# A change to a kernel

A Trainium2 kernel in raw Bass. Each change is traced through the code before it is run; then its result is given, and at the end why.

## The inputs

From the reference program:

~~~python
D_MODEL = 1024
BATCH = 1
SEQ = 512
DEPTH = 1
GRID_W = 64
CTX_LEN = 256
N_HEADS = 8
QK_NOPE_DIM = 64
QK_ROPE_DIM = 32
V_HEAD_DIM = 64
Q_LORA_RANK = 384
KV_LORA_RANK = 256
ROPE_THETA = 10000.0
CONV_DIM = 512
CONV_WIDTH = 3
D_FF = 2816
Q_BLOCK = 128
EPS = 1e-6
ATTN_DIM = N_HEADS * V_HEAD_DIM
KV_END = KV_LORA_RANK
KR_END = KV_END + QK_ROPE_DIM
Q_END = KR_END + Q_LORA_RANK
CX_END = Q_END + CONV_DIM
CB_END = CX_END + CONV_DIM
CC_END = CB_END + CONV_DIM
GA_END = CC_END + D_MODEL
GC_END = GA_END + D_MODEL
IN_COLS = GC_END
kernel_name = 'hybrid_mla_shortconv_convffn_dit_block'
_drawn_inputs = setup_inputs
def setup_inputs(seed: int = 0) -> dict:
    key = jax.random.key(seed)
    ks = jax.random.split(key, 24)
    L, D = DEPTH, D_MODEL
    def nrm(k, shape, fan_in, gain=1.0):
        return jax.random.normal(k, shape, jnp.float32) * (gain * fan_in ** -0.5)
    def norm_gain(k, shape):
        return 1.0 + 0.05 * jax.random.normal(k, shape, jnp.float32)
    def bias(k, shape):
        return 0.02 * jax.random.normal(k, shape, jnp.float32)
    return {
        'x': jax.random.normal(ks[0], (BATCH, SEQ, D), jnp.float32),
        'c': jax.random.normal(ks[1], (BATCH, D), jnp.float32),
        'ctx': jax.random.normal(ks[2], (BATCH, CTX_LEN, D), jnp.float32),
        'c_ctx': jax.random.normal(ks[3], (D,), jnp.float32),
        'w_ada': nrm(ks[4], (L, D, 6 * D), D, 0.5),
        'b_ada': bias(ks[5], (L, 6 * D)),
        'norm1_g': norm_gain(ks[6], (L, D)),
        'w_in': nrm(ks[7], (L, D, IN_COLS), D),
        'q_norm_g': norm_gain(ks[8], (L, Q_LORA_RANK)),
        'kv_norm_g': norm_gain(ks[9], (L, KV_LORA_RANK)),
        'w_uq': nrm(ks[10], (L, Q_LORA_RANK, N_HEADS * (QK_NOPE_DIM + QK_ROPE_DIM)), Q_LORA_RANK),
        'w_ukv': nrm(ks[11], (L, KV_LORA_RANK, N_HEADS * (QK_NOPE_DIM + V_HEAD_DIM)), KV_LORA_RANK),
        'conv_w': nrm(ks[12], (L, CONV_WIDTH, CONV_DIM), CONV_WIDTH),
        'conv_b': bias(ks[13], (L, CONV_DIM)),
        'w_attn_out': nrm(ks[14], (L, ATTN_DIM, D), ATTN_DIM),
        'w_conv_out': nrm(ks[15], (L, CONV_DIM, D), CONV_DIM),
        'w_o': nrm(ks[16], (L, D, D), D),
        'norm2_g': norm_gain(ks[17], (L, D)),
        'w_up': nrm(ks[18], (L, D, 2 * D_FF), D),
        'ffn_conv_w': nrm(ks[19], (L, CONV_WIDTH, 2 * D_FF), CONV_WIDTH),
        'ffn_conv_b': bias(ks[20], (L, 2 * D_FF)),
        'w_down': nrm(ks[21], (L, D_FF, D), D_FF),
        'final_g': norm_gain(ks[22], (D,)),
    }
def setup_inputs(seed=0):
    import zlib
    import numpy as np
    out = dict(_drawn_inputs(seed))
    spreads = {}
    factors = {'ctx': 8.0,
     'c_ctx': 4.159,
     'norm1_g': 3.045,
     'q_norm_g': 8.0,
     'kv_norm_g': 8.0,
     'w_uq': 4.16,
     'conv_b': 26.147,
     'norm2_g': 3.579,
     'ffn_conv_b': 8.0}
    for name, (base, spread) in spreads.items():
        noise = np.random.default_rng([zlib.crc32(name.encode()), seed]).standard_normal(out[name].shape)
        drawn = base * np.exp(spread * noise) if base else spread * noise
        out[name] = __import__('jax').numpy.asarray(drawn.astype(out[name].dtype))
    for name, factor in factors.items():
        out[name] = (out[name] * factor).astype(out[name].dtype)
    return out
~~~

## The kernel

This version passes the check below. Parts that the changes do not touch are left out, as marked.

~~~python
from contextlib import ExitStack
import numpy as np
import concourse.bass as bass
from concourse import mybir
F32 = mybir.dt.float32
F32R = mybir.dt.float32r
ACT = mybir.ActivationFunctionType
ALU = mybir.AluOpType
AX = mybir.AxisListType
P = 128
D = 1024
T = 512
C = 256
K = T + C
GRID_W = 64
HEADS = 8
NOPE, ROPE, VDIM = 64, 32, 64
QK = NOPE + ROPE
QR, KVR = 384, 256
CONV = 512
FF = 2816
EPS = 1e-6
THETA = 10000.0
KV_END = KVR
KR_END = KV_END + ROPE
Q_END = KR_END + QR
CX_END = Q_END + CONV
CB_END = CX_END + CONV
CC_END = CB_END + CONV
GA_END = CC_END + D
DT = D // P
QT, KVT, CT, FT = QR // P, KVR // P, CONV // P, FF // P
TT, CTT, KT = T // P, C // P, K // P
SCALE = float(QK) ** -0.5
SLOTS = 4
UNIT = 1024
BANK = 512
R_C, R_CC, R_BADA, R_N1, R_N2, R_FG = 0, 8, 16, 64, 72, 80
R_QG = 88
R_KVG = R_QG + QT
R_CB = R_KVG + KVT
R_CW = R_CB + CT
R_END0 = R_CW + 3 * CT
R_FW = P
R_FB = R_FW + 6 * FT
R_END = R_FB + 2 * FT
U_ADA = 0
U_Q = U_ADA + 2 * DT
U_KV = U_Q + QT
U_KR = U_KV + KVT
U_UQ = U_KR + 1
U_V = U_UQ + HEADS // 2
U_N = U_V + 1
U_CONV = U_N + 1
U_MERGE = U_CONV + 3 * CT
U_O = U_MERGE + 3 * DT
U_UP = U_O + DT
U_DOWN = U_UP + 2 * FT
U_ALL = U_DOWN + FT
CONV_SPLITS = (9, 13, 17, 21)
def build(nc, x, c, ctx, c_ctx, w_ada, b_ada, norm1_g, w_in, q_norm_g, kv_norm_g, w_uq, w_ukv, conv_w,
# ... lines 62 to 64 left out
    with stack:
        def sem(name):
            return stack.enter_context(nc.semaphore(name))
        def sb(name, shape, dt=F32, scope=stack):
            return scope.enter_context(nc.sbuf_tensor(name, shape, dt))
# ... lines 70 to 101 left out
        krot = sb("krot", [P, K], scope=cq)
# ... lines 103 to 106 left out
        ptlo = sb("ptlo", [P, KT, T], F32R, scope=att)
# ... lines 108 to 143 left out
        ps = stack.enter_context(nc.psum_tensor("ps", [P, 8, BANK], F32))
        def wide(bank):
            return ps[:, bank:bank + 2, :].rearrange("p b n -> p (b n)")[:, 0:K]
        raw_loaded = [sem(f"raw_loaded{s}") for s in range(SLOTS)]
        w_hi, w_lo, w_used = sem("w_hi"), sem("w_lo"), sem("w_used")
        S = {}
        def s(name):
            if name not in S:
                S[name] = sem(name)
            return S[name]
        def wait(e, semaphore, value):
            if not (isinstance(value, int) and value <= 0):
                e.wait_ge(semaphore, value)
        def col(t, at):
            return t[:, bass.ds(at, 1)] if not isinstance(at, int) else t[:, at:at + 1]
        def at1(t, i):
            if isinstance(i, int):
                return t[:, i, :]
            return t[:, bass.ds(i, 1), :].rearrange("p a n -> p (a n)")
        def rows_of(w, k0, k1, c0, n):
            cols = w[:, c0:c0 + n] if isinstance(c0, int) else w[:, bass.ds(c0, n)]
            return cols.rearrange("(k p) n -> p k n", p=P)[:, k0:k1, :]
        def load(sp, u, slot, pieces):
            wait(sp, w_lo, u - SLOTS + 1)
            if not isinstance(u, int):
                sp.sem_inc(s("load_turn"), 1)
            for dst, src in pieces:
                sp.dma_start(dst, src).then_inc(raw_loaded[slot], 16)
        def column_tile(slot, w, c0, kt=DT):
            view = raw[:, slot, 0:kt * P].rearrange("p (k n) -> p k n", n=P)
            h = kt // 2
            return [(view[:, 0:h, :], rows_of(w, 0, h, c0, P)), (view[:, h:kt, :], rows_of(w, h, kt, c0, P))]
        def merge_tile(slot, d):
            view = raw[:, slot, :].rearrange("p (k n) -> p k n", n=P)
            return [(view[:, 0:CT, :], rows_of(w_attn_out, 0, CT, d * P, P)),
                    (view[:, CT:2 * CT, :], rows_of(w_conv_out, 0, CT, d * P, P))]
        def down_tile(slot, k):
            r = w_down[k * P:(k + 1) * P, :] if isinstance(k, int) else w_down[bass.ds(k * P, P), :]
            return [(raw[:, slot, 0:512], r[:, 0:512]), (raw[:, slot, 512:1024], r[:, 512:1024])]
        def arrived(e, u, slot):
            e.wait_ge(raw_loaded[slot], 32 * ((u - slot) // SLOTS + 1) if isinstance(u, int) else (u - slot) * 8 + 32)
        def plain(t, slot, n=UNIT):
            return [t[:, slot, 0:n]]
        def headed_raw(slot, g):
            v = raw[:, slot, 0:g * QK].rearrange("p (g n) -> p g n", n=QK)
            r = v[:, :, NOPE:QK].rearrange("p g (a h j) -> p g a h j", a=2, h=2)
            return [v, r[:, :, :, 1, :], r[:, :, :, 0, :]]
        def headed(t, slot, g):
            v = t[:, slot, 0:g * P].rearrange("p (g n) -> p g n", n=P)
            r = v[:, :, QK:P].rearrange("p g (a h j) -> p g a h j", a=2, h=2)
            return [v[:, :, 0:QK], r[:, :, :, 0, :], r[:, :, :, 1, :]]
        def views(u, slot):
            if isinstance(u, int) and u == U_KR:
                return headed_raw(slot, DT), headed(whi, slot, DT), headed(wlo, slot, DT)
            if isinstance(u, int) and U_UQ <= u < U_UQ + 4:
                return headed_raw(slot, 2 * QT), headed(whi, slot, 2 * QT), headed(wlo, slot, 2 * QT)
            return plain(raw, slot), plain(whi, slot), plain(wlo, slot)
        def split_hi(act, u, slot):
            arrived(act, u, slot)
            wait(act, w_used, u - SLOTS + 1)
            rv, hv, _ = views(u, slot)
            for n, (r, h) in enumerate(zip(rv, hv)):
                ins = nc.scalar.activation(h, r, ACT.Copy)
            ins.then_inc(w_hi, 1)
        def split_lo(e, u, slot, engine=None):
            e.wait_ge(w_hi, u + 1)
            rv, hv, lv = views(u, slot)
            for r, h, l in zip(rv, hv, lv):
                ins = (engine or nc.gpsimd).tensor_tensor(out=l, in0=r, in1=h.bitcast(F32), op=ALU.subtract)
            ins.then_inc(w_lo, 1)
        def used(e, u):
            e.wait_ge(w_used, u + 1)
        def query_ready(e, h):
            if h % 2 == 0:
                e.wait_ge(s("q_ps"), h // 2 + 1)
            else:
                used(e, U_UQ + h // 2)
        def keys_ready(e, pair, part):
            if (pair, part) == (HEADS // 2 - 1, 1):
                used(e, U_N)
            else:
                e.wait_ge(s("k_ps"), 2 * pair + part + 1)
        flat = work[:].rearrange("p a n -> p (a n)")
        sqk = [flat[:, m * K:(m + 1) * K] for m in range(2)]
        def qval(h):
            return (work[:, 3, :], qtmp[:])[h % 2]
        def probs(g):
            if g % 3 < 2:
                return prob[:, g % 3, :]
            return flat[:, 2 * T:2 * T + K]
        kraw = flat[:, 2 * T + K:2 * T + 2 * K]
        def neg_max(g):
            return small[:, 14 + g % 4:15 + g % 4]
        def exp_sum(g, n=1):
            return small[:, 18 + g % 8:18 + g % 8 + n]
# ... lines 239 to 241 left out
        def neg_bias(g):
            return small[:, g % 4:g % 4 + 1]
        diag = work[:, 5, :]
        G = flat[:, 0:4 * P].rearrange("p (g n) -> p g n", n=P)
        def tile_of(t, slot, k, n=P):
            return t[:, slot, k * n:(k + 1) * n]
        def mm3(pe, o, l, r, start, stop):
            pe.matmul(o, l[0], r[0], start=start, stop=False)
            pe.matmul(o, l[0], r[1], start=False, stop=False)
            return pe.matmul(o, l[1], r[0], start=False, stop=stop)
        def project(pe, o, slot, hi, lo, kt=DT, k0=0, start=True, stop=True):
            for k in range(kt):
                last = mm3(pe, o, (tile_of(whi, slot, k0 + k), tile_of(wlo, slot, k0 + k)),
                           (hi[:, k, :], lo[:, k, :]), start and k == 0, stop and k == kt - 1)
            return last
        def x3_add(dve, d):
            dve.wait_ge(s("x3_sq"), d + 1)
            if d == 0:
                nc.vector.tensor_copy(work[:, 2, :], work[:, 0, :]).then_inc(s("x3_ssq"), 1)
            else:
                dve.wait_ge(s("x3_ssq"), d)
                nc.vector.tensor_tensor(out=work[:, 2, :], in0=work[:, 2, :], in1=work[:, d % 2, :], op=ALU.add).then_inc(s("x3_ssq"), 1)
        block = stack.enter_context(nc.Block())
        @block.sync
        def _(sp):
            def rows_to(g, r0, a, n):
                sp.dma_start(G[r0:r0 + n, g, :], a).then_inc(s("prm_loaded" if g == 0 else "prm_ffn_loaded"), 16)
# ... lines 269 to 295 left out
            for m in range(KVT):
                u = U_KV + m
                load(sp, u, u % SLOTS, column_tile(u % SLOTS, w_in, m * P))
            kr = raw[:, U_KR % SLOTS, 0:DT * QK].rearrange("p (k n) -> p k n", n=QK)
            load(sp, U_KR, U_KR % SLOTS, [(kr[:, k:k + 4, :], rows_of(w_in, k, k + 4, KR_END - QK, QK)) for k in (0, 4)])
            for m in range(4):
                slot = (U_UQ + m) % SLOTS
# ... lines 303 to 311 left out
            def load_ada2(n, k, g):
                wait(sp, s("ada2_used"), n - 1)
                if not isinstance(n, int):
                    sp.sem_inc(s("load_turn"), 1)
                rows = w_ada[k * P:(k + 1) * P, :] if isinstance(k, int) else w_ada[bass.ds(k * P, P), :]
                sp.dma_start(ada2[:, g % 2, :], rows[:, (2 + g) * D:(3 + g) * D]).then_inc(s(f"ada2_loaded{g % 2}"), 16)
# ... lines 318 to 326 left out
            def merge_loads(i):
                for n in range(12):
                    dd, what = n // 3, n % 3
                    d = 4 * i + dd
                    u = U_MERGE + 12 * i + n
                    slot = n % SLOTS
                    load(sp, u, slot, merge_tile(slot, d) if what == 2 else
                         column_tile(slot, w_in, (CC_END, GA_END)[what] + d * P))
                    load_ada2(4 + 12 * i + n, 1 + 3 * i + n // 4, n % 4)
# ... lines 336 to 388 left out
            def keys_split(h):
                pool.wait_ge(s("k_raw"), h // 2 * 2 + 2)
                wait(pool, s("s_ps"), TT * (h - 1))
                src = kraw[h % 2 * NOPE:(h % 2 + 1) * NOPE, :]
                if h > 0:
                    nc.gpsimd.tensor_scalar(khi[0:NOPE, h % 2, :], src, 1.0, None, ALU.mult).then_inc(s("k_hi"), 1)
                if h % 2 == 0:
                    pool.wait_ge(s("k_hi"), h + 1)
                    nc.gpsimd.tensor_tensor(out=klo[0:NOPE, 0, :], in0=src, in1=khi[0:NOPE, 0, :].bitcast(F32),
                                            op=ALU.subtract).then_inc(s("k_lo_even"), 1)
            def diagonals(h):
                pool.wait_ge(s("rsum"), h + 1)
                wait(pool, s("r_ps"), h)
                nc.gpsimd.tensor_tensor(out=diag.rearrange("p (t n) -> p t n", n=P), in0=ident[:].unsqueeze(1).to_broadcast([P, TT, P]),
                                        in1=inv_sum.unsqueeze(2).to_broadcast([P, TT, P]), op=ALU.mult).then_inc(s("diag"), 1)
            def output_lo(h):
                r = slice((h % 2) * VDIM, (h % 2 + 1) * VDIM)
                pool.wait_ge(s("o_hi"), h + 1)
                nc.gpsimd.tensor_tensor(out=qlo[r, h // 2 * 2, :], in0=work[r, 1, :], in1=qhi[r, h // 2 * 2, :].bitcast(F32),
                                        op=ALU.subtract).then_inc(s("o_lo"), 1)
# ... lines 409 to 451 left out
            def xT_copy(t):
                act.wait_ge(s("xT_ps"), t + 1)
                nc.scalar.activation(xnT[:, 4:8, t * P:(t + 1) * P], ps[:, 5 + 2 * (t % 2), :]
                                     .rearrange("p (k n) -> p k n", n=P), ACT.Copy).then_inc(s("xT_act"), 1)
# ... lines 456 to 480 left out
            def keys_raw(pair, part):
                lo, hi = ((0, T), (T, K))[part]
                keys_ready(act, pair, part)
                wait(act, s("k_lo_even"), pair)
                wait(act, s("k_lo_odd"), pair)
                nc.scalar.activation(kraw[:, lo:hi], ps[:, 6, 0:hi - lo], ACT.Copy).then_inc(s("k_raw"), 1)
# ... lines 487 to 528 left out
            def exps(g):
                act.wait_ge(s("nbias"), g + 1)
                wait(act, s("t_ps"), g - 2)
                nc.scalar.activation(probs(g), wide(2 * (g % 2)), ACT.Exp, bias=neg_bias(g), scale=q_scale[:, g % TT:g % TT + 1],
                                     accum_out=exp_sum(g)).then_inc(s("p_exp"), 1)
            def output_part(h):
                r = slice((h % 2) * VDIM, (h % 2 + 1) * VDIM)
                act.wait_ge(s("pv_ps"), 2 * h + 2)
                wait(act, s("o_sum"), h)
                nc.scalar.activation(work[r, 0, :], ps[VDIM:P, 7, :], ACT.Copy).then_inc(s("o_part"), 1)
            def output_hi(h):
                r = slice((h % 2) * VDIM, (h % 2 + 1) * VDIM)
                act.wait_ge(s("o_val"), h + 1)
                nc.scalar.activation(qhi[r, h // 2 * 2, :], work[r, 1, :], ACT.Copy).then_inc(s("o_hi"), 1)
# ... lines 543 to 639 left out
                    nc.scalar.activation(work[:, 3 * jj, :], work[:, 3 * jj, :], ACT.Silu).then_inc(s("up_silu"), 1)
                    act.wait_ge(s("f_prod"), j + 1)
                    nc.scalar.activation(at1(fhi, j), work[:, 3 * jj + 2, :], ACT.Copy).then_inc(s("f_hi"), 1)
            up(0, True)
            with act.Fori(1, FT // 2) as i:
                up(i, False)
            with act.Fori(0, (FT - 4) // 4) as i:
                for n in range(4):
                    split_hi(act, U_DOWN + 4 + 4 * i + n, n)
            for k in range(4 + (FT - 4) // 4 * 4, FT):
                split_hi(act, U_DOWN + k, k % 4)
            nc.scalar.activation(small[:, 31:32], eps[:, 0:1], ACT.Sqrt).then_inc(s("table"), 1)
            for d in range(DT):
                act.wait_ge(s("x3_sum"), d + 1)
                wait(act, s("x3_ssq"), d - 1)
                nc.scalar.activation(work[:, d % 2, :], x2T[:, d, :], ACT.Square).then_inc(s("x3_sq"), 1)
                nc.scalar.activation(yT[:, d, :], x2T[:, d, :], ACT.Copy, scale=prm[:, R_FG + d:R_FG + d + 1]).then_inc(s("y_t"), 1)
            act.wait_ge(s("x3stat_ps"), 1)
            nc.scalar.activation(small[:, 0:TT], ps[:, 7, 0:TT], ACT.Sqrt, bias=eps[:, 0:1], scale=1.0 / D).then_inc(s("x3_rms"), 1)
            for d in (3, 7):
                act.wait_ge(s("x3_rinv"), 1)
                act.wait_ge(s("y_ps"), d + 1)
                for t in range(TT):
                    nc.scalar.activation(yo[:, t, d * P:(d + 1) * P], ps[:, d, t * P:(t + 1) * P], ACT.Copy,
                                         scale=small[:, 4 + t:5 + t]).then_inc(s("y_act"), 1)
        @block.vector
        def _(dve):
            dve.wait_ge(s("chl_hi"), 1)
            nc.vector.tensor_tensor(out=chl[:, :, 2:4], in0=cvec[:], in1=chl[:, :, 0:2].bitcast(F32), op=ALU.subtract).then_inc(s("chl_lo"), 1)
            def xT_copy(t):
                dve.wait_ge(s("xT_ps"), t + 1)
                nc.vector.tensor_copy(xnT[:, 0:4, t * P:(t + 1) * P], ps[:, 4 + 2 * (t % 2), :]
                                      .rearrange("p (k n) -> p k n", n=P)).then_inc(s("xT_dve"), 1)
            for u in range(U_ADA, U_Q):
                split_lo(dve, u, u % SLOTS, nc.vector)
                if u % 2 == 1 and u // 2 < KT:
                    t = u // 2
                    dve.wait_ge(s("x_rms"), t + 1)
                    nc.vector.reciprocal(small[:, 24 + t:25 + t], small[:, 8 + t:9 + t]).then_inc(s("x_rinv"), 1)
                    dve.wait_ge(s("x_rinv"), t + 1)
                    nc.vector.tensor_scalar(xt[:, t, :], xt[:, t, :], small[:, 24 + t:25 + t], None, ALU.mult).then_inc(s("x_norm"), 1)
                if u % 2 == 1 and 1 <= u // 2 <= KT:
                    xT_copy(u // 2 - 1)
            split_lo(dve, U_Q, U_Q % SLOTS, nc.vector)
            dve.wait_ge(s("prm_ps"), 1)
            nc.vector.tensor_copy(prm[:, 2 * DT:R_END0], ps[:, 7, 0:R_END0 - 2 * DT]).then_inc(s("prm"), 1)
            used(dve, U_Q - 1)
            nc.vector.tensor_copy(rows1[:, D:2 * D], ps[0:4, 2:4, :].rearrange("p b n -> p (b n)")).then_inc(s("rows1_dve"), 1)
            dve.wait_ge(s("cols1_ps"), 1)
            dve.wait_ge(s("prm"), 1)
            cols = ps[:, 4, 0:8 * DT].rearrange("p (m s) -> p s m", s=4)
            for n, m in enumerate((mod[:, 0:2 * DT], modc[:])):
                nc.vector.tensor_tensor(out=m, in0=cols[:, n, :], in1=prm[:, R_BADA:R_BADA + 2 * DT], op=ALU.add).then_inc(s("mods1"), 1)
            dve.wait_ge(s("mods1"), 2)
            for n, m in enumerate((mod[:, 0:2 * DT], modc[:])):
                nc.vector.tensor_tensor(out=m, in0=cols[:, 2 + n, :], in1=m, op=ALU.add).then_inc(s("mods1"), 1)
            dve.wait_ge(s("mods1"), 4)
            for g, m in ((0, mod), (1, modc)):
                nc.vector.scalar_tensor_tensor(out=gain[:, g, :], in0=m[:, DT:2 * DT], scalar=1.0, in1=prm[:, R_N1:R_N1 + DT],
                                               op0=ALU.add, op1=ALU.mult).then_inc(s("mods1"), 2)
            for n in range(2 * DT):
                k, (lo, hi, dst, src) = n % DT, ((0, T, hlo, hhi), (T, K, clo, chi))[n // DT]
                dve.wait_ge(s("h_t"), n + 1)
                dve.wait_ge(s("h_hi"), n + 1)
                nc.vector.tensor_tensor(out=dst[:, k, :], in0=ht[:, n % 2, lo:hi], in1=src[:, k, :].bitcast(F32),
                                        op=ALU.subtract).then_inc(s("h_lo"), 1)
            dve.wait_ge(s("prm_ffn_ps"), 1)
            nc.vector.tensor_copy(prm[:, R_FW:R_END], ps[:, 7, R_FW:R_END]).then_inc(s("prm_ffn"), 1)
            for m in range(QT):
                dve.wait_ge(s("cq_hi"), m + 1)
                nc.vector.scalar_tensor_tensor(out=cqlo[:, m, :], in0=ps[:, m, :], scalar=prm[:, R_QG + m:R_QG + m + 1],
                                               in1=cqhi[:, m, :].bitcast(F32), op0=ALU.mult, op1=ALU.subtract).then_inc(s("cq_lo"), 1)
                if m >= 1:
                    dve.wait_ge(s("p_sq"), m + 1)
                    wait(dve, s("q_sum"), m - 1)
                    nc.vector.tensor_tensor(out=work[:, 3, :], in0=work[:, 3, :], in1=work[:, 3 + m, :], op=ALU.add).then_inc(s("q_sum"), 1)
            dve.wait_ge(s("q_rms"), 1)
            nc.vector.reciprocal(q_scale, q_rms).then_inc(s("q_rinv"), 1)
            dve.wait_ge(s("q_rinv"), 1)
            nc.vector.tensor_scalar(q_scale, q_scale, SCALE, None, ALU.mult).then_inc(s("q_rinv"), 1)
            dve.wait_ge(s("p_sq"), QT + 2)
            nc.vector.tensor_tensor(out=sqk[0], in0=sqk[0], in1=sqk[1], op=ALU.add).then_inc(s("k_ssq"), 1)
            dve.wait_ge(s("k_rms"), 1)
            nc.vector.reciprocal(sqk[0], sqk[1]).then_inc(s("k_rinv"), 1)
            used(dve, U_KR)
            dve.wait_ge(s("tab_loaded"), 16)
            kr, tmp = krot[NOPE:QK, :], krot2[NOPE:QK, :]
            nc.vector.tensor_tensor(out=kr[:, 0:T], in0=ps[NOPE:QK, 0, :], in1=tab[NOPE:QK, :], op=ALU.mult).then_inc(s("kr"), 1)
            nc.vector.tensor_tensor(out=tmp, in0=ps[QK:P, 0, :], in1=tab[QK:P, :], op=ALU.mult).then_inc(s("kr"), 1)
            nc.vector.tensor_copy(kr[:, T:K], ps[NOPE:QK, 1, 0:C]).then_inc(s("kr"), 1)
            dve.wait_ge(s("kr"), 3)
            nc.vector.tensor_tensor(out=kr[:, 0:T], in0=kr[:, 0:T], in1=tmp, op=ALU.add).then_inc(s("kr"), 1)
            def rotary_key_split(b):
                dve.wait_ge(s("kr"), 4)
                nc.vector.tensor_copy(khi[NOPE:QK, b, :], kr).then_inc(s("kr"), 1)
                dve.wait_ge(s("kr"), 5 + 2 * b)
                nc.vector.tensor_tensor(out=klo[NOPE:QK, b, :], in0=kr, in1=khi[NOPE:QK, b, :].bitcast(F32),
                                        op=ALU.subtract).then_inc(s("kr"), 1)
            def value_lo(kt):
                dve.wait_ge(s("v_hi"), kt + 1)
                nc.vector.tensor_tensor(out=vs[:, kt, :, VDIM:], in0=ps[:, kt % 4, :].rearrange("p (h n) -> p h n", n=VDIM),
                                        in1=vs[:, kt, :, 0:VDIM].bitcast(F32), op=ALU.subtract).then_inc(s("v_lo"), 1)
            def keys_lo(h):
                dve.wait_ge(s("k_hi"), h + 1)
                nc.vector.tensor_tensor(out=klo[0:NOPE, 1, :], in0=kraw[NOPE:P, :], in1=khi[0:NOPE, 1, :].bitcast(F32),
                                        op=ALU.subtract).then_inc(s("k_lo_odd"), 1)
            for h in range(HEADS):
                r1, r2 = work[NOPE:QK, 4, :], work[NOPE:QK, 5, :]
                query_ready(dve, h)
                wait(dve, s("q_rope"), 3 * h)
                for n, (r, at) in enumerate(((r1, NOPE), (r2, QK))):
                    nc.vector.tensor_tensor(out=r, in0=ps[at:at + ROPE, 4 + h % 4, :], in1=tab[at:at + ROPE, :],
                                            op=ALU.mult).then_inc(s("q_rope"), 1)
                dve.wait_ge(s("q_rope"), 3 * h + 2)
                wait(dve, s("q_lo"), h - 1)
                nc.vector.tensor_tensor(out=qval(h)[NOPE:QK, :], in0=r1, in1=r2, op=ALU.add).then_inc(s("q_rope"), 1)
                if h < KVT:
                    dve.wait_ge(s("k_rinv"), 1)
                    nc.vector.scalar_tensor_tensor(out=ckraw[:, h, :], in0=ckraw[:, h, :], scalar=prm[:, R_KVG + h:R_KVG + h + 1],
                                                   in1=sqk[0], op0=ALU.mult, op1=ALU.mult).then_inc(s("ck_t"), 1)
                if h in (2, 3):
                    m = h - 2
                    dve.wait_ge(s("ck_hi"), m + 1)
                    nc.vector.tensor_tensor(out=cklo[:, m, :], in0=ckraw[:, m, :], in1=ckhi[:, m, :].bitcast(F32),
                                            op=ALU.subtract).then_inc(s("ck_lo"), 1)
            for b in range(2):
                rotary_key_split(b)
            for kt in range(KT):
                value_lo(kt)
            def maxima(g):
                dve.wait_ge(s("s_ps"), g + 1)
                wait(dve, s("p_exp"), g - 3)
                nc.vector.reduce_max(neg_max(g), wide(2 * (g % 2)), AX.X, negate=True).then_inc(s("nmax"), 1)
                dve.wait_ge(s("nmax"), g + 1)
                nc.vector.tensor_tensor(out=neg_bias(g), in0=neg_max(g), in1=q_scale[:, g % TT:g % TT + 1], op=ALU.mult).then_inc(s("nbias"), 1)
            def inverse(h):
                dve.wait_ge(s("p_exp"), TT * (h + 1))
                wait(dve, s("diag"), h)
                nc.vector.reciprocal(inv_sum, exp_sum(TT * h, TT)).then_inc(s("rsum"), 1)
            def output_value(h):
                r = slice((h % 2) * VDIM, (h % 2 + 1) * VDIM)
                dve.wait_ge(s("o_part"), h + 1)
                wait(dve, s("o_lo"), h)
                nc.vector.tensor_tensor(out=work[r, 1, :], in0=ps[0:VDIM, 7, :], in1=work[r, 0, :], op=ALU.add).then_inc(s("o_sum"), 1)
                dve.wait_ge(s("o_sum"), h + 1)
                dve.wait_ge(s("r_ps"), h + 1)
                nc.vector.tensor_tensor(out=work[r, 1, :], in0=ps[r, 6, :], in1=work[r, 1, :], op=ALU.mult).then_inc(s("o_val"), 1)
            maxima(0)
            maxima(1)
            for g in range(HEADS * TT):
                h, t = g // TT, g % TT
                if g + 2 < HEADS * TT:
                    maxima(g + 2)
                if t == 2:
                    inverse(h)
                dve.wait_ge(s("pt_hi"), 2 * g + 1)
                nc.vector.tensor_tensor(out=ptlo[:, 0:4, t * P:(t + 1) * P], in0=ps[:, 4, :].rearrange("p (k n) -> p k n", n=P),
                                        in1=pthi[:, 0:4, t * P:(t + 1) * P].bitcast(F32), op=ALU.subtract).then_inc(s("pt_lo0"), 1)
                dve.wait_ge(s("pt_hi"), 2 * g + 2)
                nc.vector.tensor_tensor(out=ptlo[:, 4:KT, t * P:(t + 1) * P],
                                        in0=ps[:, 5, 0:K - 4 * P].rearrange("p (k n) -> p k n", n=P),
                                        in1=pthi[:, 4:KT, t * P:(t + 1) * P].bitcast(F32), op=ALU.subtract).then_inc(s("pt_lo"), 1)
                if t == 0 and h % 2 == 0:
                    keys_lo(h + 1)
                if t == 1 and h >= 1:
                    output_value(h - 1)
            output_value(HEADS - 1)
            def ada2_add(n, k, g):
                gg = g * D
                if isinstance(n, int):
                    dve.wait_ge(s(f"ada2_loaded{g % 2}"), 16 * (n // 2 + 1))
                else:
                    dve.wait_ge(s(f"ada2_loaded{g % 2}"), (n - g % 2) * 8 + 16)
                cv = cvec[:, k, 0:1] if isinstance(k, int) else cvec[:, bass.ds(k, 1), 0:1].rearrange("p a b -> p (a b)")
                if isinstance(k, int) and k == 0:
                    nc.vector.tensor_scalar(adacc[:, gg:gg + D], ada2[:, g % 2, :], cv, None, ALU.mult).then_inc(s("ada2_used"), 1)
                else:
                    dve.wait_ge(s("ada2_used"), n - 3)
                    nc.vector.scalar_tensor_tensor(out=adacc[:, gg:gg + D], in0=ada2[:, g % 2, :], scalar=cv,
                                                   in1=adacc[:, gg:gg + D], op0=ALU.mult, op1=ALU.add).then_inc(s("ada2_used"), 1)
            for j in range(CT):
                b = 3 * (j % 2)
                cx, prod, y = (work[:, b + n, :] for n in range(3))
                used(dve, U_CONV + 3 * j + 1)
                dve.wait_ge(s("c_x"), j + 1)
                nc.vector.tensor_tensor(out=prod, in0=ps[:, b + 1, :], in1=cx, op=ALU.mult).then_inc(s("c_prod"), 1)
                dve.wait_ge(s("c_mid"), j + 1)
                nc.vector.scalar_tensor_tensor(out=y[:, 1:T], in0=prod[:, 0:T - 1], scalar=prm[:, R_CW + j:R_CW + j + 1],
                                               in1=y[:, 1:T], op0=ALU.mult, op1=ALU.add).then_inc(s("c_tap"), 1)
                dve.wait_ge(s("c_tap"), 2 * j + 1)
                nc.vector.scalar_tensor_tensor(out=y[:, 0:T - 1], in0=prod[:, 1:T], scalar=prm[:, R_CW + 2 * CT + j:R_CW + 2 * CT + j + 1],
                                               in1=y[:, 0:T - 1], op0=ALU.mult, op1=ALU.add).then_inc(s("c_tap"), 1)
                dve.wait_ge(s("c_tap"), 2 * j + 2)
                used(dve, U_CONV + 3 * j + 2)
                nc.vector.tensor_tensor(out=cx, in0=ps[:, b + 2, :], in1=y, op=ALU.mult).then_inc(s("c_z"), 1)
                dve.wait_ge(s("z_hi"), j + 1)
                nc.vector.tensor_tensor(out=zlo[:, j, :], in0=cx, in1=zhi[:, j, :].bitcast(F32), op=ALU.subtract).then_inc(s("z_lo"), 1)
                if j in (1, 3):
                    for m in range(4):
                        ada2_add(4 * (j // 2) + m, j // 2, m)
            def merge_lo(i, first):
                for dd in range(4):
                    d = 4 * i + dd
                    b, w = 4 * (dd % 2), 3 * (dd % 2)
                    for m in range(3):
                        nn = 3 * dd + m
                        ada2_add(8 + 12 * i + nn, 2 + 3 * i + nn // 4, nn % 4)
                    for n in range(2):
                        used(dve, U_MERGE + 3 * d + 2)
                        dve.wait_ge(s("g_sig"), 2 * d + n + 1)
                        nc.vector.tensor_tensor(out=work[:, w + n, :], in0=ps[:, b + 2 + n, :], in1=work[:, w + n, :],
                                                op=ALU.mult).then_inc(s("m_prod"), 1)
                    dve.wait_ge(s("m_prod"), 2 * d + 2)
                    if not (first and dd < 2):
                        dve.wait_ge(s("m_lo"), d - 1)
                    nc.vector.tensor_tensor(out=work[:, w + 2, :], in0=work[:, w, :], in1=work[:, w + 1, :],
                                            op=ALU.add).then_inc(s("m_sum"), 1)
                    dve.wait_ge(s("m_hi"), d + 1)
                    nc.vector.tensor_tensor(out=at1(mlo, d), in0=work[:, w + 2, :], in1=at1(mhi, d).bitcast(F32),
                                            op=ALU.subtract).then_inc(s("m_lo"), 1)
            merge_lo(0, True)
            with dve.Fori(1, 2) as i:
                merge_lo(i, False)
            dve.wait_ge(s("rows2_ps"), 8)
            nc.vector.tensor_copy(rows2[:, 2 * D:4 * D], ps[0:1, 4:8, :].rearrange("p b n -> p (b n)")).then_inc(s("rows2_dve"), 1)
            dve.wait_ge(s("cols2_ps"), 1)
            nc.vector.tensor_tensor(out=mod[:, 2 * DT:6 * DT], in0=ps[:, 7, 0:4 * DT], in1=prm[:, R_BADA + 2 * DT:R_BADA + 6 * DT],
                                    op=ALU.add).then_inc(s("mods2"), 4)
            dve.wait_ge(s("mods2"), 4)
            nc.vector.scalar_tensor_tensor(out=gain[:, 2, :], in0=mod[:, 4 * DT:5 * DT], scalar=1.0, in1=prm[:, R_N2:R_N2 + DT],
                                           op0=ALU.add, op1=ALU.mult).then_inc(s("mods2"), 1)
            for d in range(DT):
                used(dve, U_O + d)
                dve.wait_ge(s("x2_in"), d + 1)
                nc.vector.scalar_tensor_tensor(out=x2T[:, d, :], in0=ps[:, d % 4, :], scalar=mod[:, 2 * DT + d:2 * DT + d + 1],
                                               in1=x2T[:, d, :], op0=ALU.mult, op1=ALU.add).then_inc(s("x2_sum"), 1)
                dve.wait_ge(s("x2_sq"), d + 1)
                if d == 0:
                    nc.vector.tensor_copy(work[:, 2, :], work[:, 0, :]).then_inc(s("x2_ssq"), 1)
                else:
                    dve.wait_ge(s("x2_ssq"), d)
                    nc.vector.tensor_tensor(out=work[:, 2, :], in0=work[:, 2, :], in1=work[:, d % 2, :], op=ALU.add).then_inc(s("x2_ssq"), 1)
            dve.wait_ge(s("x2_rms"), 1)
            nc.vector.reciprocal(work[:, 4, :], work[:, 3, :]).then_inc(s("x2_rinv"), 1)
            dve.wait_ge(s("x2_rinv"), 1)
            def h2_t(k):
                wait(dve, s("h2_lo"), k - 1)
                nc.vector.scalar_tensor_tensor(out=work[:, k % 2, :], in0=x2T[:, k, :], scalar=gain[:, 2, k:k + 1],
                                               in1=work[:, 4, :], op0=ALU.mult, op1=ALU.mult).then_inc(s("h2_t"), 1)
            h2_t(0)
            for k in range(DT):
                if k + 1 < DT:
                    h2_t(k + 1)
                dve.wait_ge(s("h2_hi"), k + 1)
                nc.vector.scalar_tensor_tensor(out=hlo[:, k, :], in0=work[:, k % 2, :], scalar=mod[:, 3 * DT + k:3 * DT + k + 1],
                                               in1=hhi[:, k, :].bitcast(F32), op0=ALU.add, op1=ALU.subtract).then_inc(s("h2_lo"), 1)
            def up(i, first):
                for jj in range(2):
                    j = 2 * i + jj
                    for n in range(2):
                        u, p = work[:, 3 * jj + n, :], ps[:, 2 * jj + n, :]
                        dve.wait_ge(s("up_mid"), 2 * j + n + 1)
                        nc.vector.scalar_tensor_tensor(out=u[:, 1:T], in0=p[:, 0:T - 1], scalar=col(prm, R_FW + n * FT + j),
                                                       in1=u[:, 1:T], op0=ALU.mult, op1=ALU.add).then_inc(s("up_gate" if n == 0 else "up_val"), 1)
                        dve.wait_ge(s("up_gate" if n == 0 else "up_val"), 2 * j + 1)
                        nc.vector.scalar_tensor_tensor(out=u[:, 0:T - 1], in0=p[:, 1:T], scalar=col(prm, R_FW + 4 * FT + n * FT + j),
                                                       in1=u[:, 0:T - 1], op0=ALU.mult, op1=ALU.add).then_inc(s("up_gate" if n == 0 else "up_val"), 1)
                    dve.wait_ge(s("up_val"), 2 * j + 2)
                    dve.wait_ge(s("up_silu"), j + 1)
                    if not (first and jj < 2):
                        dve.wait_ge(s("f_lo"), j - 1)
                    nc.vector.tensor_tensor(out=work[:, 3 * jj + 2, :], in0=work[:, 3 * jj, :], in1=work[:, 3 * jj + 1, :],
                                            op=ALU.mult).then_inc(s("f_prod"), 1)
                    dve.wait_ge(s("f_hi"), j + 1)
                    nc.vector.tensor_tensor(out=at1(flo, j), in0=work[:, 3 * jj + 2, :], in1=at1(fhi, j).bitcast(F32),
                                            op=ALU.subtract).then_inc(s("f_lo"), 1)
            up(0, True)
            with dve.Fori(1, FT // 2) as i:
                up(i, False)
            for d in range(DT):
                dve.wait_ge(s("d_ps"), d + 1)
                nc.vector.scalar_tensor_tensor(out=x2T[:, d, :], in0=ps[:, d, :], scalar=mod[:, 5 * DT + d:5 * DT + d + 1],
                                               in1=x2T[:, d, :], op0=ALU.mult, op1=ALU.add).then_inc(s("x3_sum"), 1)
                if d >= 1:
                    x3_add(dve, d - 1)
            x3_add(dve, DT - 1)
            dve.wait_ge(s("x3_rms"), 1)
            nc.vector.reciprocal(small[:, 4:4 + TT], small[:, 0:TT]).then_inc(s("x3_rinv"), 1)
            dve.wait_ge(s("x3_rinv"), 1)
            inv = small[:, 4:4 + TT].unsqueeze(2).to_broadcast([P, TT, P])
            for d in (0, 1, 2, 4, 5, 6):
                dve.wait_ge(s("y_ps"), d + 1)
                nc.vector.tensor_tensor(out=yo[:, :, d * P:(d + 1) * P], in0=ps[:, d, :].rearrange("p (t n) -> p t n", n=P),
                                        in1=inv, op=ALU.mult).then_inc(s("y_dve"), 1)
        @block.tensor
        def _(pe):
            pe.wait_ge(s("consts"), 4)
            pe.wait_ge(s("c_loaded"), 32)
            pe.transpose(ps[:, 7, 0:2 * DT], G[0:2 * DT, 3, :], ident[0:2 * DT, 0:2 * DT]).then_inc(s("c_ps"), 1)
            pe.wait_ge(s("chl_lo"), 1)
            def unit(u):
                pe.wait_ge(w_lo, u + 1)
            for u in range(U_ADA, U_Q):
                k, half = (u - U_ADA) // 2, (u - U_ADA) % 2
                unit(u)
                for b in range(2):
                    for w in (whi, wlo):
                        last = pe.matmul(ps[:, 2 * half + b, :], chl[:, k, :], tile_of(w, u % SLOTS, b, 512),
                                         start=k == 0 and w is whi, stop=k == DT - 1 and w is wlo)
                last.then_inc(w_used, 1)
                t = u // 2
                if u % 2 == 1 and t < KT:
                    pe.wait_ge(s("x_norm"), t + 1)
                    wait(pe, s("xT_dve"), t - 1)
                    wait(pe, s("xT_act"), t - 1)
                    for m in range(DT):
                        last = pe.transpose(ps[:, 4 + 2 * (t % 2) + m // 4, (m % 4) * P:(m % 4 + 1) * P],
                                            xt[:, t, m * P:(m + 1) * P], ident[:])
                    last.then_inc(s("xT_ps"), 1)
                if u == U_Q - 2:
                    pe.wait_ge(s("prm_loaded"), 16 * 8)
                    pe.wait_ge(s("xT_act"), KT)
                    n = R_END0 - 2 * DT
                    pe.transpose(ps[:, 7, 0:n], G[0:n, 0, :], ident[0:n, 0:n]).then_inc(s("prm_ps"), 1)
            pe.wait_ge(s("rows1_act"), 1)
            pe.wait_ge(s("rows1_dve"), 1)
            pe.wait_ge(s("xT_dve"), KT)
            for m in range(2 * DT):
                last = pe.transpose(ps[:, 4, 4 * m:4 * m + 4], rows1[:, m * P:(m + 1) * P], ident[0:4, 0:4])
            last.then_inc(s("cols1_ps"), 1)
            pe.wait_ge(s("prm"), 1)
            pe.wait_ge(s("prm_ffn_loaded"), 16 * 3)
            pe.transpose(ps[:, 7, P:2 * P], G[:, 1, :], ident[:])
            n = R_END - 2 * P
            pe.transpose(ps[:, 7, 2 * P:R_END], G[0:n, 2, :], ident[0:n, 0:n]).then_inc(s("prm_ffn_ps"), 1)
            for m in range(QT):
                u = U_Q + m
                unit(u)
                for k in range(DT):
                    if m == 0:
                        pe.wait_ge(s("h_lo"), k + 1)
                    last = mm3(pe, ps[:, m, :], (tile_of(whi, u % SLOTS, k), tile_of(wlo, u % SLOTS, k)),
                               (hhi[:, k, :], hlo[:, k, :]), k == 0, k == DT - 1)
                last.then_inc(w_used, 1)
            for n, u in enumerate((U_KV, U_KV + 1, U_KR)):
                bank = (4, 6, 0)[n]
                unit(u)
                if n == 0:
                    pe.wait_ge(s("h_lo"), 2 * DT)
                if n == 1:
                    pe.wait_ge(s("prm_ffn"), 1)
                    pe.wait_ge(s("q_sum"), QT - 1)
                    for t in range(TT):
                        last = pe.matmul(ps[:, 3, t:t + 1], work[:, 3, t * P:(t + 1) * P], ones[:, 0:1], start=True, stop=True)
                    last.then_inc(s("qstat_ps"), 1)
                if n == 2:
                    pe.wait_ge(s("cq_lo"), QT)
                project(pe, ps[:, bank + 1, 0:C], u % SLOTS, chi, clo)
                if n == 2:
                    pe.wait_ge(s("k_ssq"), 1)
                    pe.wait_ge(s("q_rms"), 1)
                    pe.matmul(ps[:, 3, 0:C], ones[:], sqk[0][:, T:K], start=True, stop=True)
                    pe.matmul(ps[:, 2, :], ones[:], sqk[0][:, 0:T], start=True, stop=True).then_inc(s("kstat_ps"), 1)
                project(pe, ps[:, bank, :], u % SLOTS, hhi, hlo).then_inc(w_used, 1)
            pe.wait_ge(s("p_raw"), KVT)
            for h in range(HEADS):
                unit(U_UQ + h // 2)
                wait(pe, s("q_rope"), 3 * (h - 3))
                wait(pe, s("q_nope"), h - 3)
                slot = (U_UQ + h // 2) % SLOTS
                for k in range(QT):
                    w = tuple(t[:, slot, (2 * k + h % 2) * P:(2 * k + h % 2 + 1) * P] for t in (whi, wlo))
                    last = mm3(pe, ps[:, 4 + h % 4, :], w, (cqhi[:, k, :], cqlo[:, k, :]), k == 0, k == QT - 1)
                last.then_inc(s("q_ps") if h % 2 == 0 else w_used, 1)
            def keys(pair, part):
                lo, hi = ((0, T), (T, K))[part]
                slot = U_N % SLOTS
                wait(pe, s("k_raw"), 2 * pair + part)
                wait(pe, s("o_val"), 2 * pair - 2)
                for k in range(KVT):
                    w = tuple(t[:, slot, k * 512 + pair * P:k * 512 + (pair + 1) * P] for t in (whi, wlo))
                    last = mm3(pe, ps[:, 6, 0:hi - lo], w, (ckhi[:, k, lo:hi], cklo[:, k, lo:hi]), k == 0, k == KVT - 1)
                last.then_inc(w_used if (pair, part) == (HEADS // 2 - 1, 1) else s("k_ps"), 1)
            pe.wait_ge(s("ck_lo"), KVT)
            pe.wait_ge(s("k_rms"), 1)
            pe.wait_ge(s("kr"), 4)
            unit(U_V)
            def values(kt):
                slot = U_V % SLOTS
                wait(pe, s("v_lo"), kt - 3)
                for k in range(KVT):
                    last = mm3(pe, ps[:, kt % 4, :], (ckhi[:, k, kt * P:(kt + 1) * P], cklo[:, k, kt * P:(kt + 1) * P]),
                               (tile_of(whi, slot, k, 512), tile_of(wlo, slot, k, 512)), k == 0, k == KVT - 1)
                last.then_inc(s("v_ps") if kt < KT - 1 else w_used, 1)
            values(0)
            values(1)
            pe.wait_ge(s("q_rope"), 3 * (HEADS - 1))
            pe.wait_ge(s("q_nope"), HEADS - 1)
            unit(U_N)
            keys(0, 0)
            values(2)
            keys(0, 1)
            for kt in range(3, KT):
                values(kt)
            def scores(g):
                h, t = g // TT, g % TT
                wait(pe, s("p_exp"), g - 1)
                if g == 0:
                    pe.wait_ge(s("q_lo"), HEADS)
                    pe.wait_ge(s("v_lo"), KT)
                    pe.wait_ge(s("kr"), 8)
                pe.wait_ge(s(("k_lo_even", "k_lo_odd")[h % 2]), h // 2 + 1)
                q = tuple(x_[0:QK, h, t * P:(t + 1) * P] for x_ in (qhi, qlo))
                for bank, lo, hi in ((1, T, K), (0, 0, T)):
                    last = mm3(pe, ps[:, 2 * (g % 2) + bank, 0:hi - lo], q,
                               (khi[0:QK, h % 2, lo:hi], klo[0:QK, h % 2, lo:hi]), True, True)
                last.then_inc(s("s_ps"), 1)
            def transposes(g):
                pe.wait_ge(s("p_exp"), g + 1)
                for half, lo, hi in ((0, 0, 4), (1, 4, KT)):
                    wait(pe, s("pt_lo" if half else "pt_lo0"), g)
                    for kt in range(lo, hi):
                        last = pe.transpose(ps[:, 4 + half, (kt - lo) * P:(kt - lo + 1) * P], probs(g)[:, kt * P:(kt + 1) * P], ident[:])
                    last.then_inc(s("t_ps" if half else "t_ps0"), 1)
            def output(h, half, part):
                pe.wait_ge(s("pt_lo"), TT * h + 2 * half + 2)
                wait(pe, s("o_val"), h)
                q = slice(half * 2 * P, (half + 1) * 2 * P)
                for kt in range(3 * part, 3 * part + 3):
                    for n, p_ in enumerate((pthi, ptlo)):
                        last = pe.matmul(ps[:, 7, q], vs[:, kt, h, :], p_[:, kt, q], start=kt == 0 and n == 0,
                                         stop=kt == KT - 1 and n == 1)
                if part == 1:
                    last.then_inc(s("pv_ps"), 1)
            def row_factors(h):
                pe.wait_ge(s("k_raw"), min(2 * (h // 2) + 4, HEADS))
                pe.wait_ge(s("diag"), h + 1)
                pe.matmul(ps[:, 6, :], ones[:], diag, start=True, stop=True).then_inc(s("r_ps"), 1)
            scores(0)
            scores(1)
            for g in range(HEADS * TT):
                h, t = g // TT, g % TT
                if g + 2 < HEADS * TT:
                    scores(g + 2)
                new_keys = t == 3 and h % 2 == 0 and h + 2 < HEADS
                if new_keys:
                    keys(h // 2 + 1, 0)
                elif t == 3:
                    output(h, 0, 0)
                if t == 0 and h >= 1:
                    output(h - 1, 0, 1)
                transposes(g)
                if t == 0 and h >= 1:
                    output(h - 1, 1, 0)
                if t == 1 and h >= 1:
                    output(h - 1, 1, 1)
                    row_factors(h - 1)
                if new_keys:
                    output(h, 0, 0)
                    keys(h // 2 + 1, 1)
            output(HEADS - 1, 0, 1)
            for part in range(2):
                output(HEADS - 1, 1, part)
            row_factors(HEADS - 1)
            for j in range(CT):
                for n in range(3):
                    u = U_CONV + 3 * j + n
                    unit(u)
                    wait(pe, s("c_z"), j - 1)
                    project(pe, ps[:, 3 * (j % 2) + n, :], u % SLOTS, hhi, hlo).then_inc(w_used, 1)
            def merge(i, first):
                for dd in range(4):
                    d, b = 4 * i + dd, 4 * (dd % 2)
                    if first and dd == 0:
                        pe.wait_ge(s("c_z"), CT - 1)
                    if not (first and dd < 2):
                        pe.wait_ge(s("m_prod"), 2 * d - 2)
                    for n in range(2):
                        m = 3 * dd + n
                        pe.wait_ge(w_lo, U_MERGE + 12 * i + m + 1)
                        project(pe, ps[:, b + n, :], m % SLOTS, hhi, hlo).then_inc(w_used, 1)
                    m = 3 * dd + 2
                    slot = m % SLOTS
                    pe.wait_ge(w_lo, U_MERGE + 12 * i + m + 1)
                    if first and dd == 0:
                        pe.wait_ge(s("z_lo"), CT)
                        pe.wait_ge(s("o_lo"), HEADS)
                    for k in range(CT):
                        mm3(pe, ps[:, b + 2, :], (tile_of(whi, slot, k), tile_of(wlo, slot, k)),
                            (qhi[:, 2 * k, :], qlo[:, 2 * k, :]), k == 0, k == CT - 1)
                    project(pe, ps[:, b + 3, :], slot, zhi, zlo, kt=CT, k0=CT).then_inc(w_used, 1)
            merge(0, True)
            with pe.Fori(1, 2) as i:
                merge(i, False)
            def mod_rows(b0):
                for b in range(b0, b0 + 4):
                    pe.matmul(ps[0:1, 4 + b % 4, :], ones[:, 0:1], adacc[:, b * 512:(b + 1) * 512], start=True, stop=True).then_inc(s("rows2_ps"), 1)
            def residual_in(d):
                wait(pe, s("x2_in"), d - 3)
                for t in range(TT):
                    last = pe.transpose(ps[:, 4 + d % 4, t * P:(t + 1) * P], xtok[:, t, d * P:(d + 1) * P], ident[:])
                last.then_inc(s("xT2_ps"), 1)
            for d in range(DT):
                unit(U_O + d)
                wait(pe, s("x2_sum"), d - 3)
                if d == 0:
                    pe.wait_ge(s("m_lo"), DT - 1)
                    pe.wait_ge(s("m_prod"), 2 * DT - 2)
                    project(pe, ps[:, 0, :], 0, mhi, mlo, kt=DT - 1, stop=False)
                    pe.wait_ge(s("m_lo"), DT)
                    mm3(pe, ps[:, 0, :], (tile_of(whi, 0, DT - 1), tile_of(wlo, 0, DT - 1)), (mhi[:, DT - 1, :], mlo[:, DT - 1, :]),
                        False, True).then_inc(w_used, 1)
                    pe.wait_ge(s("ada2_used"), 4 * DT)
                    mod_rows(0)
                else:
                    if d >= 4:
                        residual_in(d)
                    project(pe, ps[:, d % 4, :], d % SLOTS, mhi, mlo).then_inc(w_used, 1)
                if d == 1:
                    pe.wait_ge(s("rows2_act"), 1)
                    mod_rows(4)
                if d == 3:
                    pe.wait_ge(s("xtok_loaded"), 16 * TT)
                    pe.wait_ge(s("rows2_dve"), 1)
                    for m in range(4 * DT):
                        last = pe.transpose(ps[:, 7, m:m + 1], rows2[:, m * P:(m + 1) * P], ident[0:1, 0:1])
                    last.then_inc(s("cols2_ps"), 1)
                    for n in range(3):
                        residual_in(n)
                    pe.wait_ge(s("mods2"), 4)
                    residual_in(3)
            pe.wait_ge(s("x2_ssq"), DT)
            pe.matmul(ps[:, 4, :], ones[:], work[:, 2, :], start=True, stop=True).then_inc(s("x2stat_ps"), 1)
            def up(i):
                for jj in range(2):
                    j = 2 * i + jj
                    for n in range(2):
                        m = 2 * jj + n
                        pe.wait_ge(w_lo, U_UP + 4 * i + m + 1)
                        pe.wait_ge(s("up_gate" if n == 0 else "up_val"), 2 * j - 2)
                        project(pe, ps[:, m, :], m, hhi, hlo).then_inc(w_used, 1)
# ... lines 1181 to 1193 left out
            def down(k, slot, start=False):
                pe.wait_ge(w_lo, U_DOWN + k + 1)
                pe.wait_ge(s("f_lo"), k + 1)
                for n, m in enumerate((4, 5, 6, 7, 0, 1, 2, 3)):
                    if start and n == 4:
                        pe.wait_ge(s("up_val"), 2 * FT)
                    last = mm3(pe, ps[:, m, :], (tile_of(whi, slot, m), tile_of(wlo, slot, m)),
                               (at1(fhi, k), at1(flo, k)), start, False)
                last.then_inc(w_used, 1)
# ... lines 1203 to 1209 left out
            def result(d):
                pe.wait_ge(s("y_t"), d + 1)
                for t in range(TT):
                    last = pe.transpose(ps[:, d, t * P:(t + 1) * P], yT[:, d, t * P:(t + 1) * P], ident[:])
                last.then_inc(s("y_ps"), 1)
# ... lines 1215 to 1229 left out
_SHARED = ["x", "c", "ctx", "c_ctx", "w_ada", "b_ada", "norm1_g", "w_in", "q_norm_g", "kv_norm_g", "w_uq", "w_ukv",
# ... lines 1231 to 1243 left out
def kernel(**inputs):
# ... lines 1245 to 1254 left out
    for name, a in arrays.items():
        args.append(nc.dram_tensor(name, a.shape, mybir.dt.from_np(a.dtype), kind="ExternalInput").ap())
    args.append(nc.dram_tensor("out_dram", (T, D), F32, kind="ExternalOutput").ap())
# ... lines 1258 to 1261 left out
~~~

## The check

Each version is built for the chip and then run in the instruction-level simulator with its race detector on. The run must end, and the outputs must be finite and agree with the reference within bounds. A version can fail by a data race, a semaphore race, a deadlock, NaN or inf, wrong values, a read of memory that it has not written, or a refusal by the build. The simulator fills memory that was never written with NaN and refuses most reads of bytes that still belong to an earlier tile.

## Change 1, to the kernel above

~~~diff
--- before.py
+++ after.py
@@ -762,10 +762,11 @@
                     dve.wait_ge(s("ck_hi"), m + 1)
                     nc.vector.tensor_tensor(out=cklo[:, m, :], in0=ckraw[:, m, :], in1=ckhi[:, m, :].bitcast(F32),
                                             op=ALU.subtract).then_inc(s("ck_lo"), 1)
-            for b in range(2):
-                rotary_key_split(b)
             for kt in range(KT):
                 value_lo(kt)
+                if kt == 3:
+                    for b in range(2):
+                        rotary_key_split(b)
             def maxima(g):
                 dve.wait_ge(s("s_ps"), g + 1)
                 wait(dve, s("p_exp"), g - 3)
~~~

### Trace

1. The diff has one hunk, in the vector block. It deletes the loop `for b in range(2): rotary_key_split(b)` that stood before the value loop. It adds the same two calls inside that loop, after `value_lo(3)`. The moved code reads `krot[NOPE:QK]`, writes `khi[NOPE:QK, b]` and `klo[NOPE:QK, b]`, and waits on and increments `kr`. No shape, operand or increment changes.

2. The `kr` count. Before the move, four instructions bring it to 4: two products, the copy, and the add. For b=0, the split waits for 4, the copy makes 5, the wait for 5 passes, and the subtraction makes 6. For b=1, the wait for 4 passes, the copy makes 7, `5 + 2*b` = 7 passes, and the subtraction makes 8. The copy feeding each subtraction is therefore complete, as the Trainium skill's Vector page requires for a same-engine read after write. The final value is still 8.

3. Do the value stages depend on the moved increments? The tensor block has `pe.wait_ge(s("kr"), 4)` before `values(0)`. The value 4 comes from instructions ahead of the query loop, so it is still reached. The only printed wait for 8 is in `scores(0)`.

4. The value loop by hand. `values(0)` to `values(3)` use PSUM banks 0, 1, 2, 3, and their waits `kt - 3` are not positive. DVE processes kt=0 after `v_hi` 1 and gives `v_lo` 1; `values(4)` waits for 1 and reuses bank 0. `values(5)` waits for 2 and reuses bank 1. DVE kt=3 needs `v_hi` 4, hence `v_ps` 4, and no printed PE wait on that path asks for `kr` above 4.

5. `keys(0,0)` and `keys(0,1)` sit between the value groups on PE. The second waits for `k_raw` 1. `keys_raw(0,0)` on ACT waits for `k_ps` 1; its `k_lo` waits are for 0. That path needs no rotary split. DVE reaches kt=3, does the splits, then waits for `v_hi` 5 and 6. PE supplies those values before `scores(0)`, so the printed waits have no cycle.

6. First use of the rotary rows. `scores(0)` reads `khi[0:QK, 0, ...]` and `klo[0:QK, 0, ...]`, spanning rows 64 to 95. It first waits for `q_lo` 8, `v_lo` 6 and `kr` 8. Both splits for both b are complete. `scores(1)` and head 1 follow on the same PE queue. No unwritten rows are read.

7. Other writers of the key buffers. `keys_split` writes `khi[0:NOPE, ...]` and `klo[0:NOPE, 0]`; `keys_lo` writes `klo[0:NOPE, 1]`. The rotary split writes partitions 64 to 95. The later timing brings the two closer in time, but their bytes are disjoint. `kraw` occupies flat columns 1792 to 2559 of `work`, which the split does not touch.

8. PSUM. The splits have only SBUF operands: `kr`, `khi`, `klo`. They start at partition 64 in every case. PE may fill banks 0 and 1 meanwhile; the copy that read bank 1 and the products that read bank 0 finished by `kr` 4.

9. Lifetime of `krot`. It is allocated with `scope=cq`, and `ptlo` with `scope=att`. Could attention storage reuse its bytes before the delayed read? `ptlo` is first written after `pt_hi`, which follows transposes, `p_exp` and `scores(0)`. That chain contains the wait for `kr` 8, closing it for `ptlo`. Nothing printed writes `pthi` earlier than the transposes either.

10. The same question for `vs`. Its allocation and the ACT instruction that raises `v_hi` are in left-out lines. Were `vs[:, 4]` or `vs[:, 5]` to share bytes with `krot`, the old split preceded `v_lo` 1, which gates `values(4)`; now it does not. An unseen ACT wait for `kr` above 4 would likewise matter. Neither is shown, so these places remain open rather than becoming findings.

11. The last trips. After kt=5, `maxima(0)` waits for `s_ps` 1, issued after `kr` 8. DVE has already passed both splits, so this wait is reachable. Operand legality is unchanged, and no space is added.

12. The printed lines give no fault. The riskiest access is the delayed read of `krot` and write of the rotary key rows; `if g == 0: ... pe.wait_ge(s("kr"), 8)` closes it for scores and for later probability storage. The residual risk is the unseen placement of `vs` and the waits of its ACT writer, which would give a race or a hang. The forecast is a pass.

Verdict before the run: it passes the check (chance of passing: 77 in 100).

### Result

The version passed the check.

## Why change 1 passed

A near version failed with a data race:

~~~text
RaceCondition: Single-core race (core 0)
READ(krot) without proper synchronization with prior op WRITE(ptlo) which is DVE instruction #122, but this READ is only synchronized with DVE instructions through #120.
Prior Instruction I-2330 : DVE TensorTensor wait:S[pt_hi]>=3 out=[dt.float32r@ptlo_set+128:[[3072, 128], [512, 4], [1, 128]]] in=[dt.float32@ps_set+2048:[[4096, 128], [1, 512]], dt.float32@pthi_set+128:[[3072, 128], [512, 4], [1, 128]]] op=AluOpType.subtract  update:S[pt_lo0]++1
Current Instruction I-2334 : DVE TensorCopy wait:S[kr]>=4 out=[dt.float32r@khi_set+99072:[[1536, 32], [1, 768]]] in=[dt.float32@krot_set+49152:[[768, 32], [1, 768]]]  update:S[kr]++1
~~~

From that version to this one:

~~~diff
--- before.py
+++ after.py
@@ -766,5 +766,6 @@
                 value_lo(kt)
                 if kt == 3:
-                    rotary_key_split(0)
+                    for b in range(2):
+                        rotary_key_split(b)
             def maxima(g):
                 dve.wait_ge(s("s_ps"), g + 1)
@@ -802,6 +803,4 @@
                 if t == 0 and h % 2 == 0:
                     keys_lo(h + 1)
-                if g == 1:
-                    rotary_key_split(1)
                 if t == 1 and h >= 1:
                     output_value(h - 1)
@@ -1050,6 +1049,4 @@
                     pe.wait_ge(s("q_lo"), HEADS)
                     pe.wait_ge(s("v_lo"), KT)
-                    pe.wait_ge(s("kr"), 6)
-                if g == TT:
                     pe.wait_ge(s("kr"), 8)
                 pe.wait_ge(s(("k_lo_even", "k_lo_odd")[h % 2]), h // 2 + 1)
~~~

The move could most easily have broken the lifetime of `krot`. It has `scope=cq`, `ptlo` has `scope=att`, and the message's READ(krot) against WRITE(ptlo) shows that their bytes overlap.

Here both splits run inside the value loop, and `scores(0)` waits for `pe.wait_ge(s("kr"), 8)`, the second split's subtraction. The first `ptlo` write needs `pt_hi`. Its ACT writer is not printed, but it has to follow the transposes, which need `p_exp`, `nbias`, `s_ps` and so `scores(0)`. Every `krot` read is complete before those bytes change.

The near version ran `rotary_key_split(1)` at `if g == 1`, after the `ptlo` writes of g=0 and g=1, and asked for `kr` 8 only at `g == TT`. The message names the pair: I-2330, with `pt_hi` >= 3 (2·1+1), and I-2334, whose `khi_set+99072` is 64·1536+768, that is b=1. The copy's wait for `kr` 4 was long met and orders nothing against I-2330. Its source had also already been overwritten, so a later wait could not have helped.

The rule rests on the code's scopes and waits and on the message. The Trainium skill's Vector page adds that queue order alone does not make a same-engine read-after-write safe.

On a chip. No chip run of this version is shown, and a pass in the simulator leaves that open.

The trace in hindsight. Step 9 decided it: it asked whether attention storage reuses `krot` and closed `ptlo` by the wait for `kr` 8. Step 2's counts hold: 4, then 5 and 6, then 7 and 8. Step 7's `kraw` columns, 1792 to 2559, hold too. Step 9's `pthi` remark and step 10 rested on left-out lines. The pass settles step 10's doubts for the check: no detected clash of `vs` with `krot` and no blocking ACT wait. Step 9 left the overlap of `krot` and `ptlo` as a question; the near version's message confirms it.

To carry over. When the last read of a scoped buffer is moved later, find which later buffer, of any scope, may take its bytes, and trace a completion wait or an explicit drain from that read to the first write there; check that the read still comes before that write at all.
